# A change to a kernel

A Trainium2 kernel in Tile. Each change is traced through the code before it is run; then its result is given, and at the end why.

## The inputs

From the reference program:

~~~python
D_MODEL = 1024
BATCH = 1
SEQ = 512
DEPTH = 1
MOBA_HEADS = 8
MOBA_HEAD_DIM = 64
MOBA_BLOCK = 256
MOBA_TOPK = 3
MOBA_QCHUNK = 64
SWA_Q_HEADS = 8
SWA_KV_HEADS = 2
SWA_HEAD_DIM = 64
SWA_WINDOW = 128
SWA_BLOCK = 128
MEM_HEADS = 4
MEM_HEAD_DIM = 128
MEM_LEN = 256
NUM_BUCKETS = 32
MAX_EXACT = NUM_BUCKETS // 2
REL_MAX_DISTANCE = 128
N_SELF_HEADS = MOBA_HEADS + SWA_Q_HEADS
FFN_HIDDEN = 2816
CONV_WIDTH = 3
RMS_EPS = 1e-6
MOBA_W = MOBA_HEADS * MOBA_HEAD_DIM
SWA_QW = SWA_Q_HEADS * SWA_HEAD_DIM
SWA_KVW = SWA_KV_HEADS * SWA_HEAD_DIM
MEM_W = MEM_HEADS * MEM_HEAD_DIM
IN_SPLITS = (MOBA_W, MOBA_W, MOBA_W, SWA_QW, SWA_KVW, SWA_KVW, MEM_W, D_MODEL, D_MODEL, D_MODEL)
IN_WIDTH = 3 * MOBA_W + SWA_QW + 2 * SWA_KVW + MEM_W + 3 * D_MODEL
kernel_name = "hybrid_moba_swa_mem_convffn"
_drawn_inputs = setup_inputs
def setup_inputs(seed: int = 0) -> dict:
    key = jax.random.key(seed)
    ks = jax.random.split(key, 20)
    L, D, F = DEPTH, D_MODEL, FFN_HIDDEN
    return {
        "x": _normal(ks[0], (BATCH, SEQ, D), 1.0),
        "mem": _normal(ks[1], (BATCH, MEM_LEN, D), 1.0),
        "norm_mix_pre": 1.0 + _normal(ks[2], (L, D), 0.05),
        "norm_mix_post": 1.0 + _normal(ks[3], (L, D), 0.05),
        "norm_ffn_pre": 1.0 + _normal(ks[4], (L, D), 0.05),
        "norm_ffn_post": 1.0 + _normal(ks[5], (L, D), 0.05),
        "norm_mem": 1.0 + _normal(ks[6], (L, D), 0.05),
        "w_in": _normal(ks[7], (L, D, IN_WIDTH), D ** -0.5),
        "rel_bias": _normal(ks[8], (NUM_BUCKETS, N_SELF_HEADS), 0.3),
        "swa_sinks": _normal(ks[9], (L, SWA_Q_HEADS), 1.0),
        "w_mem_kv": _normal(ks[10], (L, D, 2 * MEM_W), D ** -0.5),
        "w_branch_moba": _normal(ks[11], (L, MOBA_W, D), MOBA_W ** -0.5),
        "w_branch_swa": _normal(ks[12], (L, SWA_QW, D), SWA_QW ** -0.5),
        "w_branch_mem": _normal(ks[13], (L, MEM_W, D), MEM_W ** -0.5),
        "w_out": _normal(ks[14], (L, D, D), D ** -0.5),
        "w_ffn_up": _normal(ks[15], (L, D, 2 * F), D ** -0.5),
        "ffn_conv_w": _normal(ks[16], (L, CONV_WIDTH, 2 * F), CONV_WIDTH ** -0.5),
        "ffn_conv_b": _normal(ks[17], (L, 2 * F), 0.02),
        "w_ffn_down": _normal(ks[18], (L, F, D), F ** -0.5),
    }
def setup_inputs(seed=0):
    import zlib
    import numpy as np
    out = dict(_drawn_inputs(seed))
    spreads = {}
    factors = {'ffn_conv_b': 3.461}
    for name, (base, spread) in spreads.items():
        noise = np.random.default_rng([zlib.crc32(name.encode()), seed]).standard_normal(out[name].shape)
        drawn = base * np.exp(spread * noise) if base else spread * noise
        out[name] = __import__('jax').numpy.asarray(drawn.astype(out[name].dtype))
    for name, factor in factors.items():
        out[name] = (out[name] * factor).astype(out[name].dtype)
    return out
~~~

## The kernel

This version passes the check below.

~~~python
import math
from contextlib import ExitStack
import numpy as np
import concourse.bass as bass
import concourse.tile as tile
from concourse import mybir
from concourse.masks import make_identity
from concourse._compat import with_exitstack
F32 = mybir.dt.float32
F32R = mybir.dt.float32r
AF = mybir.ActivationFunctionType
ALU = mybir.AluOpType
AX = mybir.AxisListType
PSUM = bass.MemoryType.PSUM
DRAM = bass.MemoryType.DRAM
P = 128
SEQ = 512
D = 1024
KD = D // P
TT = SEQ // P
MEM_LEN = 256
FH = 2816
NF = FH // P
EPS = 1e-6
BIG = 1e30
VLEN = 640
LATE = 4
C_QMB, C_KMB, C_VMB, C_QSW, C_KSW, C_QME = 0, 512, 1024, 1536, 2048, 2304
C_GMB, C_GSW, C_GME = 2816, 3840, 4864
@with_exitstack
def tile_hybrid_layer(
    ctx: ExitStack,
    tc: tile.TileContext,
    x, mem, norm_mix_pre, norm_mix_post, norm_ffn_pre, norm_ffn_post, norm_mem,
    w_in, rel_bias, swa_sinks, w_mem_kv, w_branch_moba, w_branch_swa, w_branch_mem,
    w_out, w_ffn_up, ffn_conv_w, ffn_conv_b, w_ffn_down,
    onehot, maskrow, out,
):
    nc = tc.nc
    act, dve, pool, pe, sp = nc.scalar, nc.vector, nc.gpsimd, nc.tensor, nc.sync
    x2, mem2, out2 = x[0], mem[0], out[0]
    win, wkv = w_in[0], w_mem_kv[0]
    cp = ctx.enter_context(tc.tile_pool(name="cp", bufs=1))
    wp = ctx.enter_context(tc.tile_pool(name="wp", bufs=3))
    mp = ctx.enter_context(tc.tile_pool(name="mp", bufs=2))
    pp = ctx.enter_context(tc.tile_pool(name="pp", bufs=2, space=PSUM))
    dr = ctx.enter_context(tc.tile_pool(name="dr", bufs=1, space=DRAM))
    ctx.enter_context(tc.manual_schedule(engines={mybir.EngineType.PE}))
    ap_stack = ExitStack()
    ap = ap_stack.enter_context(tc.tile_pool(name="ap", bufs=2))
    count = [0]
    def T(pool_, shape, dt, tag, bufs=None):
        count[0] += 1
        kw = {} if bufs is None else {"bufs": bufs}
        return pool_.tile(shape, dt, tag=tag, name=f"{tag}_{count[0]}", **kw)
    def PT(tag):
        return T(pp, [P, 512], F32, tag, {"pj": 2, "s": 3, "t": 2, "o": 1}[tag])
    def ring():
        return T(ap, [P, 512], F32R, "r", 23)
    def oring():
        return T(ap, [P, 512], F32R, "oT", 16)
    def tiny(n):
        return T(cp, [P, n], F32, f"tiny{n}", 12)
    def split(hi, lo, src, scale=None, eng=dve):
        if scale is None:
            act.activation(hi, src, AF.Copy)
            eng.tensor_tensor(lo, src, hi.bitcast(F32), op=ALU.subtract)
        else:
            act.activation(hi, src, AF.Copy, scale=scale)
            dve.scalar_tensor_tensor(lo, src, scale, hi.bitcast(F32), op0=ALU.mult, op1=ALU.subtract)
    stream = []
    units = {}
    issued = [0]
    on_pool = {0}
    def issue(upto):
        while issued[0] <= min(upto, len(stream) - 1):
            i = issued[0]
            src, into = stream[i]
            k, c = src.shape[0] // P, src.shape[1]
            raw = T(wp, [P, 1024], F32, "raw", 4)
            view = raw[:].rearrange("p (k c) -> p k c", k=k)
            sp.dma_start(view, src.rearrange("(k p) c -> p k c", p=P))
            if into is None:
                dst = T(wp, [P, 1024], F32R, "whi", 3)[:], T(wp, [P, 1024], F32R, "wlo", 3)[:]
            else:
                dst = into()
            h3, l3 = (a.rearrange("p (k c) -> p k c", k=k) for a in dst)
            split(h3, l3, view, eng=pool if i in on_pool else dve)
            units[i] = (h3, l3)
            issued[0] += 1
    def block(src, into=None):
        stream.append((src, into))
        return len(stream) - 1
    def unit(i):
        issue(i + 1)
        return units[i]
    def mm3(ps, wh, wl, xh, xl, start, stop):
        pe.matmul(ps, wh, xh, start=start, stop=False)
        pe.matmul(ps, wh, xl, start=False, stop=False)
        pe.matmul(ps, wl, xh, start=False, stop=stop)
    def product(idx, c0, act_h, act_l, kc, evac, n=SEQ, every=2):
        u = unit(idx)
        ps = PT("pj")
        for k in range(kc):
            mm3(ps[:, 0:n], u[0][:, k, c0 : c0 + P], u[1][:, k, c0 : c0 + P], act_h(k), act_l(k), k == 0, k == kc - 1)
            if (k + 1) % every == 0:
                if k == kc - 1:
                    evac(ps)
                yield
    class Filler:
        def __init__(self):
            self.tasks = []
            self.at = 0
            self.gen = None
        def add(self, name, *args, **kw):
            self.tasks.append((name, args, kw))
        def step(self, n):
            for _ in range(n):
                for p_ in pending:
                    p_[0] += 1
                while self.at < len(self.tasks):
                    if self.gen is None:
                        _, args, kw = self.tasks[self.at]
                        self.gen = product(*args, **kw)
                    try:
                        next(self.gen)
                        break
                    except StopIteration:
                        self.gen = None
                        self.at += 1
        def until(self, name):
            last = max(i for i, t in enumerate(self.tasks) if t[0] == name)
            while self.at <= last:
                self.step(1)
    fill = Filler()
    pending = []
    def later(f):
        pending.append([0, f])
    def flush(age=2):
        while pending and pending[0][0] >= age:
            pending.pop(0)[1]()
    col = lambda c: block(win[:, c : c + P])
    def merge_blocks(gcol, wb, c2):
        return [col(gcol + (2 * c2 + j) * P) for j in range(2)] + [block(wb[:, c2 * 256 : c2 * 256 + 256])]
    def moba_blocks(pr):
        return [col(c + pr * P) for c in (C_QMB, C_KMB, C_VMB)]
    b_mem = [block(wkv[:, c * P : (c + 1) * P]) for c in range(8)]
    b_qme = [col(C_QME + h * P) for h in range(4)]
    b_ksw, b_vsw = col(C_KSW), col(C_KSW + P)
    b_qsw = [col(C_QSW + pr * P) for pr in range(4)]
    b_gme = [merge_blocks(C_GME, w_branch_mem[0], c2) for c2 in range(4)]
    b_mb = [moba_blocks(0)]
    b_gsw = []
    for pr in range(1, 4):
        b_mb.append(moba_blocks(pr))
        b_gsw.append(merge_blocks(C_GSW, w_branch_swa[0], pr - 1))
    b_gsw.append(merge_blocks(C_GSW, w_branch_swa[0], 3))
    b_gmb = [merge_blocks(C_GMB, w_branch_moba[0], c2) for c2 in range(4)]
    b_out = [[block(w_out[0][k * P : (k + 1) * P, :]) for k in range(KD)] for _ in range(2)]
    b_up = []
    for f in range(NF):
        for c in (f, NF + f):
            b_up.append(block(w_ffn_up[0][:, c * P : (c + 1) * P], (lambda: extra_unit()) if len(b_up) == 2 else None))
    b_down = [block(w_ffn_down[0][k * P : (k + 1) * P, :], None if k < NF - LATE else (lambda k=k: late_unit(k))) for k in range(NF)]
    on_pool.update(b_out[1][1::2] + b_up[0:4:2])
    mem_t = []
    for t in range(2):
        mem_t.append([T(mp, [P, 512], F32, "mx", 8)[:] for _ in range(2)])
        for h in range(2):
            sp.dma_start(mem_t[t][h], mem2[t * P : (t + 1) * P, h * 512 : (h + 1) * 512])
    issue(0)
    gains = T(mp, [P, 512], F32, "gt", 2)
    for j, g in enumerate((norm_mem, norm_mix_pre, norm_ffn_pre)):
        sp.dma_start(gains[8 * j : 8 * j + 8, 0:P], g[0].rearrange("(k p) -> k p", p=P))
    ident = T(cp, [P, P], F32, "ident")
    make_identity(nc, ident)
    mhalf = T(cp, [P, 4], F32, "mhalf")
    pool.memset(mhalf[:], -0.5)
    def root(ss):
        v, r = tiny(1), tiny(1)
        dve.scalar_tensor_tensor(v[:], ss[:, 0:1], EPS, ss[:, 1:2], op0=ALU.add, op1=ALU.add)
        pool.tensor_tensor(r[:], v[:], mhalf[:, 0:1], op=ALU.pow)
        return r
    def rstd(halves):
        ss = tiny(2)
        junk = [T(mp, [P, 512], F32, "o", 3) for _ in range(2)]
        act.activation(junk[0][:], halves[0], AF.Square, scale=1.0 / math.sqrt(D), accum_out=ss[:, 0:1])
        dve.scalar_tensor_tensor(junk[1][:], halves[1], 1.0 / D, halves[1], op0=ALU.mult, op1=ALU.mult, accum_out=ss[:, 1:2])
        return root(ss)
    def norm_rows(halves):
        r = rstd(halves)
        for h in halves:
            dve.tensor_scalar(h, h, r[:], None, op0=ALU.mult)
    def transposed(rows, k, tag, hi, lo, gcol):
        ps = PT(tag)
        n = len(rows) * P
        for t, halves in enumerate(rows):
            pe.transpose(ps[:, t * P : (t + 1) * P], halves[k // 4][:, (k % 4) * P : (k % 4 + 1) * P], ident[:])
        split(hi, lo, ps[:, 0:n], gam[:, gcol + k : gcol + k + 1])
    psg = PT("t")
    pe.transpose(psg[:, 0:24], gains[0:24, 0:P], ident[0:24, 0:24])
    gam = T(cp, [P, 24], F32, "gam")
    dve.tensor_copy(gam[:], psg[:, 0:24])
    crow = ffn_conv_w.rearrange("l t (c p) -> (l t c) p", p=P)
    brow = ffn_conv_b.rearrange("l (c p) -> (l c) p", p=P)
    ra, rb_ = T(mp, [P, 512], F32, "op", 2), T(mp, [P, 512], F32, "gt", 2)
    sp.dma_start(ra[:, 0:P], crow[0:P, :])
    sp.dma_start(rb_[0:4, 0:P], crow[P:132, :])
    sp.dma_start(rb_[4:48, 0:P], brow)
    psc = PT("t")
    pe.transpose(psc[:, 0:P], ra[:, 0:P], ident[:])
    pe.transpose(psc[:, P:176], rb_[0:48, 0:P], ident[0:48, 0:48])
    conv = T(cp, [P, 176], F32, "conv")
    dve.tensor_copy(conv[:], psc[:, 0:176])
    for t in range(2):
        norm_rows(mem_t[t])
    memT = [oring() for _ in range(KD)]
    mem_h = lambda k: memT[k][:, 0:MEM_LEN]
    mem_l = lambda k: memT[k][:, MEM_LEN:SEQ]
    k_me, v_me = {}, {}
    def keep_k_me(h):
        def f(ps):
            kt = ring()
            split(kt[:, 0:MEM_LEN], kt[:, MEM_LEN:SEQ], ps[:, 0:MEM_LEN])
            k_me[h] = kt
        return f
    def keep_v_me(h):
        def f(ps):
            vs = T(mp, [P, 512], F32, "o", 3)
            act.activation(vs[:, 0:MEM_LEN], ps[:, 0:MEM_LEN], AF.Copy)
            def turn():
                pt = PT("t")
                for b in range(2):
                    pe.transpose(pt[:, b * P : (b + 1) * P], vs[:, b * P : (b + 1) * P], ident[:])
                vt = ring()
                split(vt[:, 0:MEM_LEN], vt[:, MEM_LEN:SEQ], pt[:, 0:MEM_LEN])
                v_me[h] = vt
            later(turn)
        return f
    mem_turn = lambda k: transposed(mem_t, k, "ststs"[k % 5], mem_h(k), mem_l(k), 0)
    for h in range(4):
        fill.add(f"kme{h}", b_mem[h], 0, mem_h, mem_l, KD, keep_k_me(h), n=MEM_LEN, every=2 if h else 1)
    for k in range(5):
        mem_turn(k)
    for k in range(5, KD):
        fill.step(1)
        mem_turn(k)
    fill.until("kme0")
    issue(3)
    x_t = []
    for t in range(TT):
        if t < 2:
            x_t.append([T(mp, [P, 512], F32, "mx", 8)[:] for _ in range(2)])
        else:
            xt = T(mp, [P, 1280], F32, "P", 2)
            x_t.append([xt[:, 0:512], xt[:, 512:1024]])
        for h in range(2):
            sp.dma_start(x_t[t][h], x2[t * P : (t + 1) * P, h * 512 : (h + 1) * 512])
    for h in range(4):
        fill.add(f"vme{h}", b_mem[4 + h], 0, mem_h, mem_l, KD, keep_v_me(h), n=MEM_LEN)
    for t in range(TT):
        fill.until(f"kme{t}")
        norm_rows(x_t[t])
    hTh = T(mp, [P, KD, SEQ], F32R, "hT", 2)
    hTl = T(mp, [P, KD, SEQ], F32R, "hT", 2)
    for h in range(4):
        fill.step(2)
        flush()
        transposed(x_t, 2 * h, "s", hTh[:, 2 * h, :], hTl[:, 2 * h, :], 8)
        fill.until(f"vme{h}")
        transposed(x_t, 2 * h + 1, "s", hTh[:, 2 * h + 1, :], hTl[:, 2 * h + 1, :], 8)
    h_h = lambda k: hTh[:, k, :]
    h_l = lambda k: hTl[:, k, :]
    oh = T(mp, [P, 1280], F32, "P", 2)
    sp.dma_start(oh[:, 0:VLEN], onehot)
    rb = T(mp, [P, 512], F32, "o", 3)
    pool.memset(rb[:, 0:P], 0.0)
    sp.dma_start(rb[0:32, 0:16], rel_bias)
    mrow = T(mp, [P, 1280], F32, "P", 2)
    sp.dma_start(mrow[0:16, 0:VLEN], maskrow)
    sink = T(cp, [P, 8], F32, "sink")
    nsink = T(cp, [P, 8], F32, "nsink")
    sp.dma_start(sink[:], bass.AP(tensor=swa_sinks.tensor, offset=swa_sinks.offset, ap=[[0, P], [1, 8]]))
    bvec = dr.tile([16, VLEN], F32, name="bvec")
    def bias_rows():
        for c0, c1 in ((0, 512), (512, VLEN)):
            ps = PT("t")
            pe.matmul(ps[:, 0 : c1 - c0], rb[:, 0:P], oh[:, c0:c1], start=True, stop=True)
            dve.scalar_tensor_tensor(mrow[0:16, c0:c1], ps[0:16, 0 : c1 - c0], -1.0, mrow[0:16, c0:c1], op0=ALU.mult, op1=ALU.add)
        sp.dma_start(bvec[:], mrow[0:16, 0:VLEN])
    bias_tiles = {}
    def bias_tile(head):
        n = 512 if head < 8 else 256
        tb = T(ap, [P, 512], F32, "tb", 2)
        sp.dma_start(tb[:, 0:n], bass.AP(tensor=bvec.tensor, offset=bvec.offset + head * VLEN, ap=[[1, P], [1, n]]))
        bias_tiles[head] = tb
    got = {}
    def q_pair(name):
        def f(ps):
            qa, qb = ring(), ring()
            for q, s, o in ((qa, 0, 64), (qb, 64, 0)):
                act.activation(q[s : s + 64], ps[s : s + 64], AF.Copy, scale=-0.125)
                dve.scalar_tensor_tensor(q[o : o + 64], ps[s : s + 64], -0.125, q[s : s + 64].bitcast(F32), op0=ALU.mult, op1=ALU.subtract)
            got[name] = (qa, qb)
        return f
    def k_pair(name):
        def f(ps):
            res = []
            pr_ = ps[:, ::-1]
            for s, o in ((0, 64), (64, 0)):
                kh, kl = ring(), ring()
                act.activation(kh[s : s + 64], pr_[s : s + 64], AF.Copy)
                dve.tensor_tensor(kl[s : s + 64], pr_[s : s + 64], kh[s : s + 64].bitcast(F32), op=ALU.subtract)
                act.activation(kh[o : o + 64], kh[s : s + 64].bitcast(F32), AF.Copy)
                dve.tensor_copy(kl[o : o + 64], kl[s : s + 64].bitcast(F32))
                res.append((kh, kl))
            got[name] = res
        return f
    def v_pair(name):
        def f(ps):
            vs = T(mp, [P, 512], F32, "o", 3)
            act.activation(vs[:], ps[:, ::-1], AF.Copy)
            def turn():
                pt = PT("t")
                for b in range(TT):
                    pe.transpose(pt[:, b * P : (b + 1) * P], vs[:, b * P : (b + 1) * P], ident[:])
                p3 = pt[:].rearrange("p (b c) -> p b c", b=TT)
                res = []
                for j in range(2):
                    v3 = ring()[:].rearrange("p (b c) -> p b c", b=TT)
                    split(v3[:, :, 0:64], v3[:, :, 64:128], p3[:, :, j * 64 : (j + 1) * 64])
                    res.append(v3)
                got[name] = res
            later(turn)
        return f
    def normalize(pt_, offs, sums):
        rc = tiny(4)
        dve.reciprocal(rc[:], sums[:])
        for i, (o, n) in enumerate(offs):
            dve.tensor_scalar(pt_[:, o : o + n], pt_[:, o : o + n], rc[:, i : i + 1], None, op0=ALU.mult)
    def transpose_out(blocks):
        n = len(blocks) * P
        ps = PT("t")
        for i, b in enumerate(blocks):
            pe.transpose(ps[:, i * P : (i + 1) * P], b, ident[:])
        hi = T(ap, [P, 512], F32R, "pt", 5)
        lo = T(ap, [P, 512], F32R, "pt", 5)
        split(hi[:, 0:n], lo[:, 0:n], ps[:, 0:n])
        return hi, lo
    def pv(po, v3, b, o0, pair, m0, n, first=False, last=False):
        pe.matmul(po[:, o0 : o0 + n], v3[:, 3 - b, :], pair[0][:, m0 : m0 + n], start=first, stop=False, skip_group_check=True)
        pe.matmul(po[:, o0 : o0 + n], v3[:, 3 - b, :], pair[1][:, m0 : m0 + n], start=False, stop=last, skip_group_check=True)
    def o_half(po, opair, s):
        tmp = T(mp, [P, 512], F32, "o", 3)
        act.activation(tmp[0:64], po[64:128], AF.Copy)
        dve.tensor_tensor(opair[s : s + 64], po[0:64], tmp[0:64], op=ALU.add)
    def o_split(src):
        oh_, ol_ = oring(), oring()
        split(oh_[:], ol_[:], src)
        return oh_, ol_
    def self_scores(q, kk, i, k0, n, tb, dst, limit, mn, sm):
        ps = PT("s")
        for j in range(2):
            pe.matmul(ps[:, 0:n], q[:, i * P : (i + 1) * P], kk[j][:, k0 : k0 + n], start=j == 0, stop=j == 1)
        dve.tensor_tensor_reduce(dst, ps[:, 0:n], tb[:, 0:n], 1.0, limit, ALU.add, ALU.min, mn[:, i : i + 1])
        act.activation(dst, dst, AF.Exp, bias=mn[:, i : i + 1], scale=-1.0, accum_out=sm[:, i : i + 1])
    def moba_head(head, q, kk, v3, opair, s0):
        offs = [(0, 128), (128, 256), (384, 384), (768, 512)]
        p_ = T(mp, [P, 1280], F32, "P", 2)
        mn, sm = tiny(4), tiny(4)
        blk = lambda i, b: p_[:, offs[i][0] + (i - b) * P : offs[i][0] + (i - b + 1) * P]
        def score(i):
            o, n = offs[i]
            self_scores(q, kk, i, 512 - n, n, bias_tiles[head], p_[:, o : o + n], 3e38, mn, sm)
        for i in (3, 2, 1):
            score(i)
        yield
        score(0)
        normalize(p_, offs, sm)
        yield
        t0 = transpose_out([blk(i, 0) for i in range(4)])
        t1 = transpose_out([blk(1, 1), blk(2, 1), blk(3, 1), blk(3, 3)])
        yield
        po = PT("o")
        pv(po, v3, 0, 0, t0, 0, 512, first=True)
        t2 = transpose_out([blk(2, 2), blk(3, 2)])
        pv(po, v3, 1, 128, t1, 0, 384)
        pv(po, v3, 3, 384, t1, 384, 128)
        yield
        pv(po, v3, 2, 256, t2, 0, 256, last=True)
        o_half(po, opair, s0)
        yield
    def swa_head(head, q, kk, v3, opair, s0):
        offs = [(0, 128), (128, 256), (384, 256), (640, 256)]
        p_ = T(mp, [P, 1280], F32, "P", 2)
        mn, sm, es = tiny(4), tiny(4), tiny(4)
        blk = lambda i, b: p_[:, offs[i][0] + (i - b) * P : offs[i][0] + (i - b + 1) * P]
        def score(i):
            o, n = offs[i]
            self_scores(q, kk, i, (3 - i) * P, n, bias_tiles[8 + head], p_[:, o : o + n], nsink[:, head : head + 1], mn, sm)
        for i in (3, 2, 1):
            score(i)
        yield
        score(0)
        act.activation(es[:], mn[:], AF.Exp, bias=sink[:, head : head + 1])
        dve.tensor_tensor(sm[:], sm[:], es[:], op=ALU.add)
        normalize(p_, offs, sm)
        yield
        t0 = transpose_out([blk(0, 0), blk(1, 0), blk(2, 2), blk(3, 2)])
        t1 = transpose_out([blk(1, 1), blk(2, 1), blk(3, 3)])
        yield
        po = PT("o")
        pv(po, v3, 0, 0, t0, 0, 256, first=True)
        pv(po, v3, 2, 256, t0, 256, 256)
        pv(po, v3, 1, 128, t1, 0, 256)
        pv(po, v3, 3, 384, t1, 256, 128, last=True)
        o_half(po, opair, s0)
        yield
    def mem_head(q, kt, vt, out_):
        qh, ql = q
        p_ = T(mp, [P, 1280], F32, "P", 2)
        mn, sm = tiny(4), tiny(4)
        for g in range(2):
            ps = PT("s")
            for j in range(2):
                isl = slice((2 * g + j) * P, (2 * g + j + 1) * P)
                dst = ps[:, j * 256 : (j + 1) * 256]
                pe.matmul(dst, qh[:, isl], kt[:, 0:256], start=True, stop=False)
                pe.matmul(dst, qh[:, isl], kt[:, 256:512], start=False, stop=False)
                pe.matmul(dst, ql[:, isl], kt[:, 0:256], start=False, stop=True)
            dve.tensor_reduce(mn[:, 2 * g : 2 * g + 2], ps[:].rearrange("p (a b) -> p a b", a=2), axis=AX.X, op=ALU.min)
            for j in range(2):
                i = 2 * g + j
                act.activation(p_[:, i * 256 : (i + 1) * 256], ps[:, j * 256 : (j + 1) * 256], AF.Exp, bias=mn[:, i : i + 1], scale=-1.0, accum_out=sm[:, i : i + 1])
            yield
        normalize(p_, [(i * 256, 256) for i in range(4)], sm)
        pts = [transpose_out([p_[:, i * 256 + b * P : i * 256 + (b + 1) * P] for i in range(4)]) for b in range(2)]
        yield
        po = PT("o")
        for b in range(2):
            mm3(po[:], vt[:, b * P : (b + 1) * P], vt[:, 256 + b * P : 256 + (b + 1) * P], pts[b][0][:], pts[b][1][:], b == 0, b == 1)
        out_.append(o_split(po[:]))
        yield
    def drive(gen, steps):
        for n in steps:
            next(gen)
            fill.step(n)
            flush()
        assert next(gen, None) is None
    merged, mT, gates = [], [], {}
    def add_merge(branch, c2, blocks, oT):
        def gate(j):
            def f(ps):
                g = T(mp, [P, 512], F32, "gt", 2)
                act.activation(g[:], ps[:], AF.Tanh, scale=0.5)
                gates[j] = g
            return f
        def mix(j):
            def f(ps):
                g, c = gates[j], 2 * c2 + j
                if branch == 0:
                    m = T(mp, [P, 512], F32, "mx", 8)
                    merged.append(m)
                    dve.scalar_tensor_tensor(m[:], g[:], 1.0, ps[:], op0=ALU.add, op1=ALU.mult)
                else:
                    dve.scalar_tensor_tensor(g[:], g[:], 1.0, ps[:], op0=ALU.add, op1=ALU.mult)
                    pool.tensor_tensor(merged[c][:], merged[c][:], g[:], op=ALU.add)
                if branch == 2:
                    mh, ml = ring(), ring()
                    split(mh[:], ml[:], merged[c][:], 0.5)
                    mT.append((mh, ml))
            return f
        for j in range(2):
            fill.add(f"gate{branch}_{2 * c2 + j}", blocks[j], 0, h_h, h_l, KD, gate(j))
        for j in range(2):
            fill.add(f"mix{branch}_{2 * c2 + j}", blocks[2], j * P, lambda k: oT[k][0][:], lambda k: oT[k][1][:], 4, mix(j))
    o_me, o_sw, o_mb = [], [], []
    def q_mem(h):
        def f(ps):
            qh, ql = ring(), ring()
            split(qh[:], ql[:], ps[:], -1.0 / math.sqrt(128.0))
            got[f"qme{h}"] = (qh, ql)
        return f
    add = lambda name, idx, evac: fill.add(name, idx, 0, h_h, h_l, KD, evac)
    for h in range(4):
        add(f"qme{h}", b_qme[h], q_mem(h))
    add("ksw", b_ksw, k_pair("ksw"))
    add("vsw", b_vsw, v_pair("vsw"))
    for pr in range(4):
        add(f"qsw{pr}", b_qsw[pr], q_pair(f"qsw{pr}"))
    fill.until("qme0")
    flush(0)
    bias_rows()
    for h in range(4):
        fill.until(f"qme{h}")
        drive(mem_head(got[f"qme{h}"], k_me[h], v_me[h], o_me), (2, 3, 2, 1))
    bias_tile(8)
    dve.tensor_scalar(nsink[:], sink[:], -1.0, None, op0=ALU.mult)
    for c2 in range(4):
        add_merge(0, c2, b_gme[c2], o_me)
    def add_moba(pr):
        for nm, idx, kind in zip("qkv", b_mb[pr], (q_pair, k_pair, v_pair)):
            add(f"{nm}mb{pr}", idx, kind(f"{nm}mb{pr}"))
    add_moba(0)
    for pr in range(4):
        fill.until(f"qsw{pr}")
        flush(0)
        opair = T(mp, [P, 512], F32, "op", 2)
        for j in range(2):
            h = 2 * pr + j
            bias_tile(8 + h + 1 if h < 7 else 0)
            drive(swa_head(h, got[f"qsw{pr}"][j], got["ksw"][h // 4], got["vsw"][h // 4], opair, 64 * j), (2, 3, 2, 0))
        o_sw.append(o_split(opair[:]))
    for pr in range(1, 4):
        add_moba(pr)
        add_merge(1, pr - 1, b_gsw[pr - 1], o_sw)
    add_merge(1, 3, b_gsw[3], o_sw)
    for c2 in range(4):
        add_merge(2, c2, b_gmb[c2], o_mb)
    for pr in range(4):
        fill.until(f"vmb{pr}")
        if len(pending):
            fill.step(2)
        flush(0)
        opair = T(mp, [P, 512], F32, "op", 2)
        for j in range(2):
            h = 2 * pr + j
            if h < 7:
                bias_tile(h + 1)
            drive(moba_head(h, got[f"qmb{pr}"][j], got[f"kmb{pr}"][j], got[f"vmb{pr}"][j], opair, 64 * j), (2, 3, 2, 1, 0))
        o_mb.append(o_split(opair[:]))
    fill.until("mix2_7")
    gpost = [T(ap, [P, 512], F32, "tb", 2) for _ in range(2)]
    for h in range(2):
        sp.dma_start(gpost[h][:], bass.AP(tensor=norm_mix_post.tensor, offset=norm_mix_post.offset + h * 512, ap=[[0, P], [1, 512]]))
    x1 = {}
    h1l = T(mp, [P, KD, SEQ], F32R, "hT", 2)
    h1h = T(mp, [P, KD, SEQ], F32R, "hT", 2)
    for t in range(TT):
        x1[t] = [T(mp, [P, 512], F32, "mx", 8) for _ in range(2)]
        for h in range(2):
            sp.dma_start(x1[t][h][:], x2[t * P : (t + 1) * P, h * 512 : (h + 1) * 512])
    def post_norm(banks, gain):
        ss = tiny(2)
        ys = []
        for h in range(2):
            junk = T(mp, [P, 512], F32, "o", 3)
            act.activation(junk[:], banks[h][:], AF.Square, scale=1.0 / math.sqrt(D), accum_out=ss[:, h : h + 1])
            y = T(mp, [P, 512], F32, "gt" if h else "op", 2)
            dve.tensor_tensor(y[:], banks[h][:], gain[h][:], op=ALU.mult)
            ys.append(y)
        return root(ss), ys
    def mix_norm(t, banks):
        r, ys = post_norm(banks, gpost)
        for h in range(2):
            dve.scalar_tensor_tensor(x1[t][h][:], ys[h][:], r[:], x1[t][h][:], op0=ALU.mult, op1=ALU.add)
        r2 = rstd([a[:] for a in x1[t]])
        for h in range(2):
            dve.tensor_scalar(ys[h][:], x1[t][h][:], r2[:], None, op0=ALU.mult)
        return [y[:] for y in ys]
    def h1_turn(half, rows, k, tag):
        c = slice(half * 256, half * 256 + 256)
        transposed(rows, k, tag, h1h[:, k, c], h1l[:, k, c], 16)
    def out_block(banks, half, k, t, u):
        for h in range(2):
            a = slice((2 * half + t) * P, (2 * half + t + 1) * P)
            mh, ml = mT[k]
            wh, wl = u[0][:, 0, h * 512 : (h + 1) * 512], u[1][:, 0, h * 512 : (h + 1) * 512]
            st, end = k == 0, k == KD - 1
            pe.matmul(banks[t][h][:], mh[:, a], wh, start=st, stop=False)
            pe.matmul(banks[t][h][:], mh[:, a], wl, start=False, stop=False)
            pe.matmul(banks[t][h][:], ml[:, a], wh, start=False, stop=end)
            if turns and half == 1 and k >= KD - 2:
                turns.pop(0)()
    rows, turns = {}, []
    for half, tags in ((0, ("ss", "tt")), (1, (("pj", "pj"), "so"))):
        banks = [[PT(tg) for tg in tags[t]] for t in range(2)]
        late = []
        for k in range(KD):
            u = unit(b_out[half][k])
            out_block(banks, half, k, 0, u)
            if k < KD - 2:
                out_block(banks, half, k, 1, u)
            else:
                late.append((k, u))
        rows[half] = [mix_norm(2 * half, banks[0])]
        for k, u in late:
            out_block(banks, half, k, 1, u)
        rows[half].append(mix_norm(2 * half + 1, banks[1]))
        turns = [(lambda k=k: h1_turn(0, rows[0], k, "t")) for k in range(KD)]
    extra = [T(mp, [P, 1280], F32R, "P", 2) for _ in range(2)]
    extra_unit = lambda: tuple(e[:, 0:1024] for e in extra)
    early = {}
    for i in range(3):
        ps = PT("pj" if i < 2 else "s")
        u = unit(b_up[i])
        for k in range(KD):
            mm3(ps[:, 0:256], u[0][:, k], u[1][:, k], h1h[:, k, 0:256], h1l[:, k, 0:256], k == 0, k == KD - 1)
        early[i] = (ps, u)
    turn1 = lambda k: h1_turn(1, rows[1], k, "tstso"[k % 5])
    for k in range(5):
        turn1(k)
    ap_stack.close()
    fp = ctx.enter_context(tc.tile_pool(name="fp", bufs=2))
    gT = T(fp, [P, NF, SEQ], F32, "gT", 1)
    def conv_tile(i):
        f, val = i // 2, i % 2
        ch = f + NF * val
        if i in early:
            ps, u = early[i]
            issue(b_up[i] + 1)
            a = 256
        else:
            u = unit(b_up[i])
            ps = PT("pj")
            a = 0
        for k in range(KD):
            mm3(ps[:, a:512], u[0][:, k], u[1][:, k], h1h[:, k, a:512], h1l[:, k, a:512], k == 0, k == KD - 1)
            if i == 0 and k + 5 < KD:
                turn1(k + 5)
        c = T(fp, [P, 512], F32, "c", 4)
        act.activation(c[:], ps[:], AF.Identity, scale=conv[:, 88 + ch : 89 + ch], bias=conv[:, 132 + ch : 133 + ch])
        dve.scalar_tensor_tensor(c[:, 1:512], ps[:, 0:511], conv[:, 44 + ch : 45 + ch], c[:, 1:512], op0=ALU.mult, op1=ALU.add)
        dve.scalar_tensor_tensor(c[:, 2:512], ps[:, 0:510], conv[:, ch : ch + 1], c[:, 2:512], op0=ALU.mult, op1=ALU.add)
        return c
    for f in range(NF):
        cg = conv_tile(2 * f)
        act.activation(cg[:], cg[:], AF.Gelu_apprx_tanh)
        cv = conv_tile(2 * f + 1)
        pool.tensor_tensor(gT[:, f, :], cg[:], cv[:], op=ALU.mult)
    gffn = [T(fp, [P, 512], F32, "gffn", 2) for _ in range(2)]
    for h in range(2):
        sp.dma_start(gffn[h][:], bass.AP(tensor=norm_ffn_post.tensor, offset=norm_ffn_post.offset + h * 512, ap=[[0, P], [1, 512]]))
    order = (2, 3, 0, 1)
    dtag = {2: "ss", 3: "tt", 0: "so", 1: ("pj", "pj")}
    bank = {t: [PT(tg) for tg in dtag[t]] for t in order}
    late_w = []
    def late_unit(k):
        if not late_w:
            late_w.extend(T(mp, [P, KD, SEQ], F32R, "hT", 2) for _ in range(2))
        q = 2 * (k - (NF - LATE))
        return tuple(w_[:, q : q + 2, :].rearrange("p a c -> p (a c)") for w_ in late_w)
    def down(k, t, h, u, gh, gl):
        a = slice(t * P, (t + 1) * P)
        st, end = k == 0, k == NF - 1
        wh, wl = u[0][:, 0, h * 512 : (h + 1) * 512], u[1][:, 0, h * 512 : (h + 1) * 512]
        pe.matmul(bank[t][h][:], gh[:, a], wh, start=st, stop=False)
        pe.matmul(bank[t][h][:], gh[:, a], wl, start=False, stop=False)
        pe.matmul(bank[t][h][:], gl[:, a], wh, start=False, stop=end)
    late = []
    for k in range(NF):
        gh, gl = T(fp, [P, 512], F32R, "gh", LATE + 1), T(fp, [P, 512], F32R, "gl", LATE + 1)
        split(gh[:], gl[:], gT[:, k, :])
        u = unit(b_down[k])
        if k < NF - LATE:
            for t in order:
                for h in range(2):
                    down(k, t, h, u, gh, gl)
        else:
            late.append((k, u, gh, gl))
    for t in order:
        for h in range(2):
            for k, u, gh, gl in late:
                down(k, t, h, u, gh, gl)
        r, ys = post_norm(bank[t], gffn)
        for h in range(2):
            y = ys[h]
            dve.scalar_tensor_tensor(y[:], y[:], r[:], x1[t][h][:], op0=ALU.mult, op1=ALU.add)
            (sp if h else act).dma_start(out2[t * P : (t + 1) * P, h * 512 : (h + 1) * 512], y[:])
_INS = ["x", "mem", "norm_mix_pre", "norm_mix_post", "norm_ffn_pre", "norm_ffn_post", "norm_mem",
        "w_in", "rel_bias", "swa_sinks", "w_mem_kv", "w_branch_moba", "w_branch_swa", "w_branch_mem",
        "w_out", "w_ffn_up", "ffn_conv_w", "ffn_conv_b", "w_ffn_down"]
_OUTS = [((1, 512, 1024), "float32")]
def _shape_constants():
    c = np.arange(VLEN)
    dist = c - 127
    n = np.maximum(dist, 0)
    nf = np.maximum(n, 1).astype(np.float32)
    large = 16 + (np.log(nf / np.float32(16)) / np.float32(math.log(8.0)) * np.float32(16)).astype(np.int32)
    bucket = np.where(n < 16, n, np.minimum(large, 31))
    onehot = np.zeros((P, VLEN), np.float32)
    onehot[bucket, c] = 1.0
    mask = np.zeros((16, VLEN), np.float32)
    mask[:, dist < 0] = BIG
    mask[8:, dist >= 128] = BIG
    return {"onehot": onehot, "maskrow": mask}
def kernel(**inputs):
    import concourse.bacc as _bacc
    from concourse.bass_utils import run_bass_kernel_spmd as _run
    nc = _bacc.Bacc("TRN2", target_bir_lowering=False, num_devices=1)
    arrays, args = {}, []
    given = {n: np.ascontiguousarray(inputs[n]) for n in _INS}
    given.update(_shape_constants())
    for name, a in given.items():
        arrays[f"in_{name}_dram"] = a
        args.append(nc.dram_tensor(f"in_{name}_dram", a.shape, mybir.dt.from_np(a.dtype), kind="ExternalInput").ap())
    for i, (shape, dtype) in enumerate(_OUTS):
        args.append(nc.dram_tensor(f"out_{i}_dram", shape, mybir.dt.from_np(np.dtype(dtype)), kind="ExternalOutput").ap())
    with tile.TileContext(nc, schedule_with_timeline_sim=True) as tc:
        tile_hybrid_layer(tc, *args)
    r = _run(nc, [arrays], core_ids=[0])
    return r.results[0]["out_0_dram"]
~~~

## The check

Each version is built for the chip and then run in the instruction-level simulator with its race detector on. The run must end, and the outputs must be finite and agree with the reference within bounds. A version can fail by a data race, a semaphore race, a deadlock, NaN or inf, wrong values, a read of memory that it has not written, or a refusal by the build. The simulator fills memory that was never written with NaN and refuses most reads of bytes that still belong to an earlier tile. Tile gives a tile its slot at its first write; tiles of one tag take their slots in the order in which the code first writes them, while other ready work may be reordered; a deadlock over slots is found when the kernel is built.

## Change 1, to the kernel above

~~~diff
--- before.py
+++ after.py
@@ -229,7 +229,7 @@
             vs = T(mp, [P, 512], F32, "o", 3)
             act.activation(vs[:, 0:MEM_LEN], ps[:, 0:MEM_LEN], AF.Copy)
             def turn():
-                pt = PT("t")
+                pt = PT("s")
                 for b in range(2):
                     pe.transpose(pt[:, b * P : (b + 1) * P], vs[:, b * P : (b + 1) * P], ident[:])
                 vt = ring()
@@ -321,7 +321,7 @@
             vs = T(mp, [P, 512], F32, "o", 3)
             act.activation(vs[:], ps[:, ::-1], AF.Copy)
             def turn():
-                pt = PT("t")
+                pt = PT("s")
                 for b in range(TT):
                     pe.transpose(pt[:, b * P : (b + 1) * P], vs[:, b * P : (b + 1) * P], ident[:])
                 p3 = pt[:].rearrange("p (b c) -> p b c", b=TT)
@@ -490,6 +490,7 @@
         add(f"qsw{pr}", b_qsw[pr], q_pair(f"qsw{pr}"))
     fill.until("qme0")
     flush(0)
+    fill.until("qme1")
     bias_rows()
     for h in range(4):
         fill.until(f"qme{h}")
@@ -546,10 +547,12 @@
         for h in range(2):
             junk = T(mp, [P, 512], F32, "o", 3)
             act.activation(junk[:], banks[h][:], AF.Square, scale=1.0 / math.sqrt(D), accum_out=ss[:, h : h + 1])
+            if h:
+                r = root(ss)
             y = T(mp, [P, 512], F32, "gt" if h else "op", 2)
             dve.tensor_tensor(y[:], banks[h][:], gain[h][:], op=ALU.mult)
             ys.append(y)
-        return root(ss), ys
+        return r, ys
     def mix_norm(t, banks):
         r, ys = post_norm(banks, gpost)
         for h in range(2):
@@ -570,7 +573,7 @@
             pe.matmul(banks[t][h][:], mh[:, a], wh, start=st, stop=False)
             pe.matmul(banks[t][h][:], mh[:, a], wl, start=False, stop=False)
             pe.matmul(banks[t][h][:], ml[:, a], wh, start=False, stop=end)
-            if turns and half == 1 and k >= KD - 2:
+            if turns and half == 1 and k + t >= KD - 1:
                 turns.pop(0)()
     rows, turns = {}, []
     for half, tags in ((0, ("ss", "tt")), (1, (("pj", "pj"), "so"))):
@@ -590,6 +593,8 @@
         turns = [(lambda k=k: h1_turn(0, rows[0], k, "t")) for k in range(KD)]
     extra = [T(mp, [P, 1280], F32R, "P", 2) for _ in range(2)]
     extra_unit = lambda: tuple(e[:, 0:1024] for e in extra)
+    while turns:
+        turns.pop(0)()
     early = {}
     for i in range(3):
         ps = PT("pj" if i < 2 else "s")
~~~

### Trace

1. The hunks.
- `keep_v_me.turn`: `PT("t")` becomes `PT("s")`. The bank moves from a 2-slot tag to a 3-slot tag.
- `v_pair.turn`: the same move.
- `fill.until("qme1")` goes in before `bias_rows()`. It shifts PE order, ring tiles and tags P and o.
- `post_norm`: `r = root(ss)` moves into the loop at h = 1, before the second `y`. It touches tiny1 and ss.
- `out_block`: the guard becomes `k + t >= KD - 1`, which changes how many `turns` are popped.
- `while turns: turns.pop(0)()` is added before `early`. It touches tag t, h1h, h1l and the rows[0] tiles.

2. `keep_v_me` on tag s. Can an s bank be held by work that needs a later PE instruction? The turn writes `pt`, and `split` into one `ring()` frees it. Rings taken by then are at most 4 kme, 4 vme and 2 qme = 10 of 23, so the split never waits for a ring. The neighbours on s are `transposed(x_t, ..., "s", ...)`, whose evacuations write hTh/hTl. PE is manually scheduled, so s tiles are first written in PE order, and each bank is freed by ACT and DVE work that needs no later matmul. The vme3 turn runs at `flush(0)` after `until("qme0")`. It writes columns 0:256 and reads the same 0:256.

3. `v_pair` on tag s. The new neighbours are score banks. A mem score bank is freed by the reduce and two Exps, which need `p_` (tag P, 2 slots) and tiny4. A self score bank needs `tb` and `p_` as well. Heads are driven one at a time, so the transposes that free an older `p_` come earlier on PE. The turn itself needs two rings, counted next because hunk 3 shifts them. The score groups live in their own banks, so the transposes share no zero region with an open group.

4. `until("qme1")`, step by step. A KD product takes four steps, and finishing one costs the first chunk of the next. After `until("qme0")` the filler stands one chunk into qme1. The new call runs qme1 chunks 2 to 4 and qme2 chunk 1. `drive` then gives 8 steps per mem head:
- h=0: qme2 2-4, qme3 1-4, ksw 1.
- h=1: ksw 2-4, vsw 1-4, qsw0 1.
- h=2: qsw0 2-4, qsw1 1-4, qsw2 1.
- h=3: qsw2 2-4, qsw3 1-4, then one step with `self.at` equal to the task count, which does nothing.

5. Do 23 rings suffice? The cumulative count is kme 4, vme 8, qme 16, ksw 20, vsw 22, qsw0 24, qsw1 26, qsw2 28, qsw3 30. Each finished mem head frees 4 (kt, vt, qh, ql). The qsw0 evacuation comes inside h=2, when heads 0 and 1 have all their matmuls earlier on PE: 8 free, and 30 is below 31. The vsw turn has age 2 or more only inside h=2, where its total of 22 fits without any release. The s bank is therefore not pinned.

6. Late `bias_rows`. `rb` holds an o slot, and `oh` and `mrow` hold both P slots, until it runs. Does qme1 or the first chunk of qme2 need either tag? `q_mem` uses only `ring()` and `split`, so no. The first `p_` comes after `bias_rows`. The first read of bvec is `bias_tile(8)`, after the mem heads. That order stands.

7. Downstream drift. The swa heads give 8 × 7 = 56 steps. The tasks are 4 merges × 12 = 48, then mb0 with 12; qmb0 and kmb0 finish in the swa phase. Those add 6 rings to ksw 4, vsw 2 and at most a few qsw rings, under 23. `until("vmb0")` then ends one chunk past vmb0, where it also ended before, so the moba phase is unshifted. In it a v turn meets at most 8 + 8 rings. Fill per pair is 24 steps against 16 driven, so it never runs two pairs ahead. `o_me` holds four entries before any mix0 runs.

8. `root` moved. At h = 1 both accumulators have been emitted: `ss[:, 0:1]` on the first trip and `ss[:, 1:2]` just above. `r` is bound on the last trip and returned. tiny1 still sees v then r, with no other tiny1 tile between. Operands are unchanged: pool reads SBUF only. Both callers unpack `r, ys`.

9. Pops under the new guard. In half 1, t = 0 qualifies only at k = 7: two h trips, two pops. t = 1 qualifies at k = 6 and 7: four pops. That is 6, so chunks 0 to 5 are done and 6 and 7 are left. Are 6 and 7 lost? The line `turns = [(lambda k=k: h1_turn(0, rows[0], k, "t")) ...]` sits in the loop over `half` and runs again after half 1. It discards the two leftovers and creates all 8 anew.

10. So `while turns` runs 8 turns, not 2. Chunks 0 to 5 of columns 0:256 are written twice, 6 and 7 once. Are the second writes equal to the first? They read `rows[0]`, whose y tiles get their last write from the `tensor_scalar` in `mix_norm(0)` and `mix_norm(1)`. The same values follow. `early`, the first reader of h1h and h1l, comes after. The repeated ACT write of hi against the earlier DVE read of hi is a hazard Tile tracks.

11. Are the rows[0] tiles still theirs? Tags op and gt have 2 slots, and rows[0] fills all four. `mix_norm(2)` and `mix_norm(3)` ask for them before these turns are written in code. A slot passes at the first write, after every accessor of the old tile, so those y writes wait for the eighth repeated turn. Does that close a cycle? The turns need PE past the late `out_block`s, a t bank and a split into h1h/h1l.

12. Late blocks write banks s and o and need mT and weights, not `mix_norm(2)`. Tag t is free of half 1 banks, and each t bank is freed by its split. The splits are ready work that may be scheduled ahead of the blocked y, as was already required of the later turns against `mix_norm(2)`. Then the y slots free, `mix_norm(2)` drains the pj banks, and `early` gets them after the turns in PE order. `mix_norm(3)` junk tiles (tag o) follow the rstd junk of `mix_norm(2)`; no turn uses SBUF tag o. No cycle appears.

13. After that, `turn1` reads rows[1] into tags t, s and o. The s bank of `early[2]` is one of three, with one held by half 1 and one for `turn1`. The o bank is drained by `mix_norm(3)`. Nothing there was moved.

14. Weighing. No fault followed to an end; the cost is six redundant transposes. The riskiest new access is the late read of rows[0] after two norms have claimed its tags. It is closed by first-write slots, with the repeated turns needing nothing from those norms, and chunks 6 and 7 are run by the added `while turns` loop. The forecast is that the version builds, ends and agrees with the reference; the residual risk is a slot deadlock at build.

Verdict before the run: it passes the check (chance of passing: 85 in 100).

### Result

The version passed the check.

## Why change 1 passed

A near version deadlocked:

~~~text
DeadlockException: Deadlock detected!
Tile P_142_650 (needed by I-661, InstActivation from kernel.py::434) is waiting for a slot of tag 'P' of pool 'mp' (bufs=2); all of that tag's slots are held by P_125_585, P_127_590.
Tile whi_179_832 (needed by I-834, InstActivation from kernel.py::66) is waiting for a slot of tag 'whi' of pool 'wp' (bufs=3); all of that tag's slots are held by whi_137_633, whi_150_697, whi_166_767.
Tile raw_236_1107 (needed by I-1108, InstDMACopy from kernel.py::82) is waiting for a slot of tag 'raw' of pool 'wp' (bufs=4); all of that tag's slots are held by raw_178_830, raw_196_908, raw_206_964, raw_225_1047.
[cut]
~~~

From that version to this one:

~~~diff
--- before.py
+++ after.py
@@ -491,8 +491,8 @@
     fill.until("qme0")
     flush(0)
+    fill.until("qme1")
+    bias_rows()
     for h in range(4):
         fill.until(f"qme{h}")
-        if h == 1:
-            bias_rows()
         drive(mem_head(got[f"qme{h}"], k_me[h], v_me[h], o_me), (2, 3, 2, 1))
     bias_tile(8)
~~~

The easiest place to break was the position of `bias_rows()`. `oh` and `mrow` take tag P with `bufs` of 2, and both are last used inside `bias_rows`. Each `mem_head` asks for one more P tile as `p_`.

PE is under `manual_schedule`, so its matmuls keep code order. In this version `fill.until("qme1")` and `bias_rows()` both stand before the loop over the four heads. The extra products evacuate through `q_mem`, which takes rings and no P tile, so the bias matmuls wait on no `p_`.

In the near version `bias_rows()` ran under `if h == 1:`, after head 0 had been driven. Head 0's Exp writes `p_`. Its transposes, which read `p_`, precede the bias matmuls on PE, while those matmuls must run before `oh` and `mrow` let go.

The message shows the slot wait of this ring: P_142_650, needed by the activation I-661, waits while P_125_585 and P_127_590 hold both slots. Line 434, counted from the hunk headers, is the Exp in `mem_head`, so the first is `p_`. The other two counts differ by two, as those of `oh` and `mrow` do with `rb` made between them. The whi and raw waits are likely consequences of the stopped PE stream.

The slot rule comes from the section on the check and the message; the order comes from the code.

The repeated turns also hold: rows[0] is unchanged, and each y write of `mix_norm(2)` and `mix_norm(3)` waits for the turns that read the old tile in its slot.

On a chip. No chip run of this version is shown, and a pass in the simulator leaves that open.

The trace in hindsight. The forecast was right. Step 6 decided it: both P slots are held until `bias_rows`, and "The first `p_` comes after `bias_rows`".

Step 11 is false in "those y writes wait for the eighth repeated turn". `halves[k // 4]` makes turns 0 to 3 read the op tiles and 4 to 7 the gt tiles, so the op writes wait only for the fourth.

Step 14 is false in "six redundant transposes". Six turns are redundant, with two `pe.transpose` each: twelve.

Step 14 also ranked the rows[0] reads as riskiest; the near run points to the P slots, which step 6 had closed. The pass settles the open doubt about a slot deadlock at build.

To carry over. When a call that last uses long-held tiles is moved past other work on a manually ordered engine, check that nothing now before it on that engine waits for a new tile of the same tag while those tiles hold all of its slots.
